# Ten-stage forward pass mixing feed-forward, state-space and attention layers, 256 tokens

A Trainium2 kernel in raw Bass, and a series of changes to it. Each change is traced through the code, then its result is given.

SP streams weight chunks into three `raw` slots; ScalarE rounds each to a high part, VectorE subtracts to get the low part, and the tensor engine multiplies high and low parts into PSUM. Each stage begins with a norm: GpSimd squares and sums `h`, the tensor engine's `stats` sums over partitions, and ScalarE takes the result into `rstd`, or into `rtok` for the token-major stages moba, ab and mla. In those three stages ScalarE evacuates each projected row into one of two `tk` buffers or into `vtok`, or both; a row in `tk` GpSimd and VectorE normalise and rotate where its entry in `TOK` says so, the tensor engine transposes it and ScalarE copies it out. Each engine runs its own program in order, and counted semaphores such as `wlo_ready`, `w_used` and `rowt` order the engines against each other.

## The inputs

The reference program's inputs, by name, type and shape:

~~~text
x: float32 [1, 256, 1024]
ffn_norm: float32 [2, 2, 1024]
ffn_w_gate: float32 [2, 2, 1024, 2816]
ffn_w_up: float32 [2, 2, 1024, 2816]
ffn_w_down: float32 [2, 2, 2816, 1024]
mix_norm: float32 [2, 1024]
s5_w_in: float32 [1, 1024, 1024]
s5_a_re: float32 [1, 64, 64]
s5_a_im: float32 [1, 64, 64]
s5_log_dt: float32 [1, 64]
s5_b_re: float32 [1, 64, 64, 16]
s5_b_im: float32 [1, 64, 64, 16]
s5_c_re: float32 [1, 64, 16, 64]
s5_c_im: float32 [1, 64, 16, 64]
s5_d: float32 [1, 1024]
s5_w_glu: float32 [1, 1024, 1024]
s5_w_out: float32 [1, 1024, 1024]
moba_w_qkv: float32 [1, 1024, 3072]
moba_q_norm: float32 [1, 128]
moba_k_norm: float32 [1, 128]
moba_w_out: float32 [1, 1024, 1024]
norm_mix_g_2: float32 [2, 1024]
norm_mlp_g_2: float32 [2, 1024]
ab_w_in_2: float32 [1, 1024, 2304]
a_q_norm_g_2: float32 [1, 64]
a_k_norm_g_2: float32 [1, 64]
ab_w_out_2: float32 [1, 1024, 1024]
rel_bias_2: float32 [32, 8]
c_w_down_2: float32 [1, 1024, 416]
c_q_norm_g_2: float32 [1, 256]
c_kv_norm_g_2: float32 [1, 128]
c_w_uq_2: float32 [1, 256, 1536]
c_w_ukv_2: float32 [1, 128, 2048]
c_w_out_2: float32 [1, 1024, 1024]
mlp_w1_2: float32 [2, 1024, 4096]
mlp_w2_2: float32 [2, 4096, 1024]
final_norm_g_2: float32 [1024]
~~~

## The kernel

This version passes the check below. Parts that the changes do not touch are left out, as marked.

~~~python
from contextlib import ExitStack
import numpy as np
import concourse.bass as bass
from concourse import mybir
ALU = mybir.AluOpType
ACT = mybir.ActivationFunctionType
AX = mybir.AxisListType
F32 = mybir.dt.float32
F32R = mybir.dt.float32r
BF16 = mybir.dt.bfloat16
P = 128
T = 256
TT = T // P
D = 1024
KT = D // P
CH = 2048
EPS = 1e-6
NSLOT = 3
FFN_IT = 2816 // (2 * P)
MLP_IT = 4096 // (2 * P)
BODY = 6
NP_S5 = 32
NC = T // 2
NEG = -1e30
PI = 3.1415925
STAGES = [("ffn0", 3 * FFN_IT), ("s5", 12), ("ffn1", 3 * FFN_IT), ("ffn2", 3 * FFN_IT), ("moba", 16),
          ("ffn3", 3 * FFN_IT), ("ab", 13), ("mlp0", 2 * MLP_IT), ("mla", 9), ("mlp1", 2 * MLP_IT)]
FIRST = {}
N_CHUNKS = 0
# ... lines 30 to 32 left out
NORM_OF = {name: k for k, (name, _) in enumerate(STAGES)}
BEFORE = {}
# ... lines 35 to 40 left out
N_NORMS = len(STAGES) + 1
C_GAIN = 0
C_SD = C_GAIN + N_NORMS * KT
C_A = C_SD + KT
C_ID = C_A + 3 * NP_S5
C_RM = C_ID + P
C_RC = C_RM + 2 * TT * 16
C_RA = C_RC + 2 * TT * 16
C_END = C_RA + 2 * TT * 32
G_MQ, G_MK, G_AQ, G_AK, G_CQ, G_CKV, G_END = 0, 128, 256, 320, 384, 640, 768
def build(nc, wstream, xT, params, tgain, s5b, s5c, causal, onehot, logn, relb, out, scratch):
    ctx = ExitStack()
    sems = {}
    def S(name):
        if name not in sems:
            sems[name] = ctx.enter_context(nc.semaphore(name))
        return sems[name]
    at = [16512]
    def sb(name, shape, dt=F32, where=None):
        size = (2 if dt == BF16 else 4) * int(np.prod(shape[1:]))
        off = at[0] if where is None else where
# ... lines 62 to 64 left out
    with ctx:
# ... lines 66 to 76 left out
        WB = 4 * 2 * NC * 4
# ... lines 78 to 95 left out
        BT = sb("BT", [P, 32, P])
        CL = sb("CL", [P, 2, 2, NP_S5, 32])
        K0 = sb("K0", [P, KT, P])
        LB = sb("LB", [P, 2, 2, NP_S5, 32])
# ... lines 100 to 141 left out
        ps = ctx.enter_context(nc.psum_tensor("ps", [P, 8, 512], F32))
        block = ctx.enter_context(nc.Block())
        ident = par[:, C_ID:C_ID + P]
        def gain(k, j):
            return par[:, C_GAIN + k * KT + j:C_GAIN + k * KT + j + 1]
        def rope(c, n):
            v = par[:, c:c + 2 * TT * n].rearrange("p (a t n) -> p a t n", a=2, t=TT)
            return v[:, 0], v[:, 1]
        def at_iter(base, per, i):
            return base if i is None else i * per + base
# ... lines 152 to 159 left out
        def bank2(b):
            return ps[:, b, :].rearrange("p (m t) -> p m t", m=2)
# ... lines 162 to 167 left out
        Q = {n: sm[:, i, :] for i, n in enumerate(names)}
        a_re = par[:, C_A:C_A + NP_S5]
        a_im = par[:, C_A + NP_S5:C_A + 2 * NP_S5]
        log_dt = par[:, C_A + 2 * NP_S5:C_A + 3 * NP_S5]
        def row(dst, W=256, norm=None, rope=None, v=None, dup=False, rev=False):
            return dict(dst=dst, W=W, norm=norm, rope=rope, v=v, dup=dup, rev=rev)
        def reversed_tiles(v):
            return v.rearrange("p m (t c) -> p (m t) c", t=TT)[:, :, ::-1]
        RM, RA, RC = (C_RM, 16), (C_RA, 32), (C_RC, 16)
        TOK = {
            "moba": [row(None, v=(0, 256, 256 * q)) for q in range(4)]
            + [row(("q", 2 * q), norm=(2, 128, G_MQ), rope=(0, 2, 128, *RM)) for q in range(4)]
            + [row(("k", 2 * q), norm=(2, 128, G_MK), rope=(0, 2, 128, *RM)) for q in range(4)],
            "ab": [row(("q", 2 * q), norm=(4, 64, G_AQ), rope=(0, 4, 64, *RA)) for q in range(2)]
            + [row(("k", 0), W=128, norm=(2, 64, G_AK), rope=(0, 2, 64, *RA), v=(128, 128, 0), dup=True)]
            + [row(("q", 4 + 2 * q), rev=True) for q in range(2)] + [row(("k", 2 + 2 * q)) for q in range(2)]
            + [row(None, v=(0, 256, 128 + 256 * q)) for q in range(2)],
            "mla": [row(("cq", 0), norm=(1, 256, G_CQ)),
                    row(("ckv", 0), W=160, norm=(1, 128, G_CKV), rope=(128, 1, 32, *RC))],
        }
        for st, rows in TOK.items():
            for q, c in enumerate(rows):
                c["q"] = q
# ... lines 191 to 193 left out
        HEADS = {
# ... lines 195 to 222 left out
        def tk_ready(st, c):
            if c["rope"]:
                return S(st + "_roped"), c["n_rope"] + 1
            if c["norm"]:
                return S(st + "_normed"), normed_upto(st, c)
            return S(st + "_tk"), 2 * c["n_dst"] + 2
        def evacuated(st, c):
            if c["v"]:
                return S(st + "_evac"), sum(x["v"] is not None for x in TOK[st][:c["q"] + 1])
            return S(st + "_tk"), 2 * c["n_dst"] + 2
        def normed_upto(st, c):
            return sum(TT * x["norm"][0] for x in TOK[st][:c["q"] + 1] if x["norm"])
        def token_major(k):
            return k < len(STAGES) and STAGES[k][0] in TOK
        @block.sync
        def _(sp):
            def load(n, i, slot):
                if i is not None or n >= NSLOT:
                    sp.wait_ge(S("wlo_ready"), at_iter(n - NSLOT + 1, NSLOT, i))
                src = wstream[n] if i is None else wstream[bass.ds(i * NSLOT + n, 1)].rearrange("o p c -> (o p) c")
                sp.dma_start(raw[:, slot, :], src).then_inc(S(f"raw_landed{slot}"), 16)
            sp.dma_start(par[:, :], params).then_inc(S("par_loaded"), 16)
            sp.dma_start(h[:, :, :], xT.rearrange("(k p) t -> p k t", p=P)).then_inc(S("x_loaded"), 16)
            for n in range(NSLOT):
                load(n, None, n)
            with sp.Fori(0, N_CHUNKS // NSLOT - 1) as i:
                for n in range(NSLOT):
                    load(NSLOT + n, i, n)
            sp.wait_ge(S("wlo_ready"), N_CHUNKS - NSLOT + 1)
            sp.dma_start(raw[:, N_CHUNKS % NSLOT, :], wstream[0]).then_inc(S(f"raw_landed{N_CHUNKS % NSLOT}"), 16)
            sp.wait_ge(S("out_ready"), KT)
            sp.dma_start(out.rearrange("(k p) t -> p k t", p=P), h[:, :, :]).then_inc(S("out_stored"), 16)
            sp.wait_ge(S("out_stored"), 16)
        @block.gpsimd
        def _(pool):
            n_chain = [0]
            def chain(ins):
                n_chain[0] += 1
                ins.then_inc(S("pool_chain"), 1)
                pool.wait_ge(S("pool_chain"), n_chain[0])
            def norm_scale(k):
                for b in range(4):
                    if k == 0:
                        pool.wait_ge(S("x_loaded"), 16)
                    else:
                        pool.wait_ge(S("h_ready"), 4 * (k - 1) + b + 1)
                    hb = h[:, 2 * b:2 * b + 2, :]
                    chain(pool.tensor_tensor(sq[:, 2 * b:2 * b + 2, :], hb, hb, ALU.mult))
                    if b:
                        chain(pool.tensor_tensor(sq[:, 0:2, :], sq[:, 0:2, :], sq[:, 2 * b:2 * b + 2, :], ALU.add))
                    else:
                        chain(pool.tensor_tensor(sq[:, 0, :], sq[:, 0, :], power[:, 2:3].to_broadcast([P, T]), ALU.add))
                pool.tensor_tensor(sq[:, 0, :], sq[:, 0, :], sq[:, 1, :], ALU.add).then_inc(S("ss_summed"), 1)
                if token_major(k):
                    pool.wait_ge(S("ms_copied"), [n for n in range(k + 1) if token_major(n)].index(k) + 1)
                    pool.tensor_tensor(rtok[:, :], rtok[:, :], power[:, 0:1].to_broadcast([P, TT]), ALU.pow)\
                        .then_inc(S("rtok_ready"), 1)
            def token_rows(st, _):
                for c in TOK[st]:
                    if not c["dst"]:
                        continue
                    b = c["n_dst"] % 2
                    if c["norm"]:
                        hn, w, _g = c["norm"]
                        pool.wait_ge(S(st + "_tk"), 2 * c["n_dst"] + 2)
                        src = tk[b][:, :, 0:hn * w]
                        pool.tensor_tensor(tsq[b][:, :, 0:hn * w], src, src, ALU.mult).then_inc(S(st + "_sq"), 1)
                        pool.wait_ge(S(st + "_red"), c["n_norm"] + 1)
                        ms = tred[b][:, :, 0:hn]
                        chain(pool.tensor_scalar(ms, ms, 1.0 / w, EPS, ALU.mult, ALU.add))
                        pool.tensor_tensor(trr[b][:, :, 0:hn], ms,
                                           power[:, 0:1].unsqueeze(2).to_broadcast([P, TT, hn]), ALU.pow)\
                            .then_inc(S(st + "_root"), 1)
                    if c["rope"]:
                        c0, hn, w, table, half = c["rope"]
                        pool.wait_ge(S(st + "_normed"), normed_upto(st, c))
                        cos, sin = rope(table, half)
                        x = tk[b][:, :, c0:c0 + hn * w].rearrange("p t (h d) -> p t h d", h=hn)
                        rope_steps(pool, chain, x, tsq[b][:, :, :].rearrange("p t c -> p (t c)"), cos, sin, half)
                        if c["dup"]:
                            for t in range(TT):
                                chain(pool.tensor_copy(
                                    tsq[b][:, t, :].rearrange("p (v e d) -> p v e d", v=2, e=2),
                                    tk[b][:, t, 0:128].rearrange("p (v d) -> p v d", v=2).unsqueeze(2)
                                    .to_broadcast([P, 2, 2, 64])))
                        if c["dst"][0] == "ckv":
                            chain(pool.memset(krp[:, :, 0:64], 0.0))
                            chain(pool.tensor_copy(krp[:, :, 64:96], tk[b][:, :, 128:160]))
                        pool.nop().then_inc(S(st + "_roped"), 1)
# ... lines 312 to 395 left out
            norm_scale(4)
            token_rows("moba", pool)
            normalise("moba")
            norm_scale(5)
            pool.dma_start(rb[:, :], relb).then_inc(S("rb_loaded"), 16)
            pool.dma_start(oh[:, :], onehot).then_inc(S("rb_loaded"), 16)
            pool.dma_start(lgn[:, :], logn).then_inc(S("rb_loaded"), 16)
            norm_scale(6)
            pool.wait_ge(S("bvec_ready"), 1)
            pool.dma_start(scratch, bvec[:, :]).then_inc(S("bvec_stored"), 16)
            pool.wait_ge(S("bvec_stored"), 16)
            for hd in range(8):
                dst = biasA[:, hd, :] if hd < 5 else biasB[:, hd - 5, :]
                src = bass.AP(scratch.tensor, hd * 512, [[1, P], [1, 384]])
                pool.dma_start(dst, src).then_inc(S("bias_loaded"), 16)
            token_rows("ab", pool)
            normalise("ab")
            norm_scale(7)
            norm_scale(8)
            token_rows("mla", pool)
            normalise("mla")
            norm_scale(9)
            norm_scale(10)
        @block.tensor
        def _(pe):
# ... lines 421 to 426 left out
            def chunk_ready(n, i):
                pe.wait_ge(S("wlo_ready"), at_iter(n + 1, BODY, i))
            def proj(n, i, bank, operand=None, wait_k=None):
                ohi, olo = operand or (xhi, xlo)
                slot = n % NSLOT
                chunk_ready(n, i)
                for m in range(2):
                    for k in range(KT):
                        if m == 0 and wait_k:
                            pe.wait_ge(*wait_k(k))
                        w = slice(m * P, (m + 1) * P)
                        last = mm3(half_bank(bank, m), whi_b[slot][:, k, w], wlo_b[slot][:, k, w],
                                   ohi[:, k, :], olo[:, k, :], k == 0, k == KT - 1)
                last.then_inc(S("w_used"), 1)
            def proj_tok(n, bank, W, wait_k=None):
                slot = n % NSLOT
                chunk_ready(n, None)
                for tt in range(TT):
                    for k in range(KT):
                        if tt == 0 and wait_k:
                            pe.wait_ge(*wait_k(k))
                        t = slice(tt * P, (tt + 1) * P)
# ... lines 449 to 451 left out
            def x_wait(k_norm):
                return lambda k: (S("xlo_ready"), KT * k_norm + k + 1)
            def stats(k, tok=False):
                pe.wait_ge(S("ss_summed"), k + 1)
                if k == 0:
                    pe.wait_ge(S("ones_set"), 2)
                if tok:
                    for tt in range(TT):
                        last = mm(ps[:, 7, tt:tt + 1], sq[:, 0, tt * P:(tt + 1) * P], ones[:, 0:1], True, True)
                else:
                    last = mm(ps[:, 7, 0:T], ones[:, :], sq[:, 0, :], True, True)
                last.then_inc(S("ss_done"), 1)
# ... lines 464 to 499 left out
            def mlp(st):
                F, k = FIRST[st], NORM_OF[st]
                proj(F, None, 4, wait_k=x_wait(k))
                start_stage(k)
                zero_acc()
                stats(k)
                with pe.Fori(0, (MLP_IT - 1) // 3) as i:
                    for u in range(3):
                        n = F + 1 + 2 * u
                        pe.wait_ge(S("up_scaled"), at_iter(BEFORE[st]["us"] + 1 + u, 3, i))
                        proj(n, i, 4 + (1 + u) % 3)
                        down(st, n + 1, u, i, u)
                down(st, F + 2 * MLP_IT - 1, MLP_IT - 1, None, (MLP_IT - 1) % 3, final=True)
            def s5():
# ... lines 514 to 531 left out
                last.then_inc(S("s5_bT"), 1)
                start_stage(k)
                pe.wait_ge(S("s5_k0"), 4)
                pe.wait_ge(S("s5_bt"), 8)
                for q in range(4):
                    if q == 3:
                        pe.wait_ge(S("root_ready"), 2)
                    proj(F + q, None, 4 + q, wait_k=x_wait(k) if q == 0 else None)
                    if q == 0:
                        stats(k)
                def drive(j):
                    if j == 0:
                        pe.wait_ge(S("s5_u"), 4)
# ... lines 545 to 580 left out
            def transposes(st, c):
                n = c["n_dst"]
                b, bank = n % 2, 2 + n % 2
                pe.wait_ge(*tk_ready(st, c))
                if n >= 2:
                    pe.wait_ge(S(st + "_rowT"), n - 1)
                src = tsq[b] if c["dup"] else tk[b]
                for m in range(2):
                    for t in range(TT):
                        if c["dst"][0] == "ckv" and m == 1:
                            o, x = ps[0:96, bank, T + t * P:T + (t + 1) * P], krp[:, t, :]
                        else:
                            o, x = ps[:, bank, m * T + t * P:m * T + (t + 1) * P], src[:, t, m * P:(m + 1) * P]
                        last = pe.transpose(o, x, ident)
                last.then_inc(S(st + "_rowt"), 1)
            def project_rows(st):
                F, k = FIRST[st], NORM_OF[st]
                start_stage(k)
                rows = TOK[st]
                waiting = []
                for c in rows:
                    q = c["q"]
                    if q >= 3:
                        pe.wait_ge(*evacuated(st, rows[q - 3]))
                    proj_tok(F + q, 4 + q % 3, c["W"] + (c["v"][1] if c["v"] and c["dst"] else 0),
                             wait_k=x_wait(k) if q == 0 else None)
                    if q == 0:
                        stats(k, tok=True)
                    if len(waiting) == 2:
                        transposes(st, waiting.pop(0))
                    if c["dst"]:
                        waiting.append(c)
                for c in waiting:
                    transposes(st, c)
            def attention(st, o_banks):
                F, hs = FIRST[st], HEADS[st]
                n = len(hs)
                def turn(s):
                    pe.wait_ge(S(st + "_pn"), s + 1)
# ... lines 620 to 626 left out
                def pv(s):
                    hd = hs[s]
                    pe.wait_ge(S(st + "_ptc"), s + 1)
                    if hd["tile"] >= 2:
                        pe.wait_ge(S(st + "_olo"), hd["tile"] - 1)
                    o = ps[hd["row"]:hd["row"] + hd["dv"], 4 + hd["tile"] % 2, 0:T]
                    for kt in range(TT):
# ... lines 634 to 648 left out
                else:
                    pe.wait_ge(S(st + "_rowT"), sum(c["dst"] is not None for c in TOK[st]))
                    pe.wait_ge(S(st + "_evac"), sum(c["v"] is not None for c in TOK[st]))
                for s in range(n + 3):
                    if s < n:
# ... lines 654 to 665 left out
            def mla_up():
                F = FIRST["mla"] + 2
# ... lines 668 to 722 left out
            ffn("ffn3")
            pe.wait_ge(S("h_ready"), 4 * NORM_OF["ab"])
            dilated_rows()
            project_rows("ab")
# ... lines 727 to 735 left out
        def _(act):
            def split_hi(n, i=None):
                slot = n % NSLOT
                act.wait_ge(S(f"raw_landed{slot}"), at_iter(16 * (n // NSLOT + 1), 16 * BODY // NSLOT, i))
                if i is not None or n >= NSLOT:
                    act.wait_ge(S("w_used"), at_iter(n - NSLOT + 1, BODY, i))
                act.copy(whi[:, slot, :], raw[:, slot, :]).then_inc(S("whi_ready"), 1)
            def x_high(k):
                if k == 0:
                    act.wait_ge(S("x_loaded"), 16)
                    act.wait_ge(S("par_loaded"), 16)
                for j in range(KT):
                    if k:
                        act.wait_ge(S("h_ready"), 4 * (k - 1) + j // 2 + 1)
                    act.activation(xhi[:, j, :], h[:, j, :], ACT.Copy, scale=gain(k, j)).then_inc(S("xhi_ready"), 1)
            def out_projection(st, F):
                for q in range(3):
                    split_hi(F + q + 2)
                x_high(NORM_OF[st] + 1)
                split_hi(F + 5)
            def root(k):
                act.wait_ge(S("ss_done"), k + 1)
                if token_major(k):
                    act.copy(rtok[:, :], ps[:, 7, 0:TT]).then_inc(S("ms_copied"), 1)
                else:
                    act.activation(rstd[:, :], ps[:, 7, 0:T], ACT.Sqrt).then_inc(S("root_ready"), 1)
            def silu(st, i0, i):
                act.wait_ge(S("gate_scaled"), at_iter(BEFORE[st]["gs"] + i0 + 1, 2, i))
                act.activation(gs[:, :, :], gs[:, :, :], ACT.Silu).then_inc(S("gate_activated"), 1)
            def hidden(st, i0, i, b, per, n_old):
                act.wait_ge(S("hidden_ready"), at_iter(BEFORE[st]["hid"] + i0 + 1, per, i))
                if n_old is not None:
                    act.wait_ge(S("w_used"), at_iter(n_old + 1, BODY, i))
                act.copy(hid_hi(b), us[:, :, :]).then_inc(S("hidden_hi_ready"), 1)
            def ffn(st):
                F = FIRST[st]
                split_hi(F + 2)
                split_hi(F + 3)
                root(NORM_OF[st])
                silu(st, 0, None)
                hidden(st, 0, None, 0, 2, None)
                with act.Fori(0, (FFN_IT - 1) // 2) as i:
                    for u in range(2):
                        c = F + 2 + 3 * u
                        split_hi(c + 2, i)
# ... lines 781 to 783 left out
                        split_hi(c + 4, i)
                x_high(NORM_OF[st] + 1)
                split_hi(F + 3 * FFN_IT + 1)
            def mlp(st):
                F = FIRST[st]
                split_hi(F + 2)
                root(NORM_OF[st])
                hidden(st, 0, None, 0, 3, None)
                with act.Fori(0, (MLP_IT - 1) // 3) as i:
                    for u in range(3):
                        c = F + 1 + 2 * u
                        split_hi(c + 2, i)
                        hidden(st, 1 + u, i, (1 + u) % 3, 3, F + 2 * (1 + u) - 4)
                        split_hi(c + 3, i)
                if st != "mlp1":
                    x_high(NORM_OF[st] + 1)
                    split_hi(F + 2 * MLP_IT + 1)
            def s5_angles():
# ... lines 802 to 806 left out
                act.activation(Q["s"], Q["r"], ACT.Sin).then_inc(S("s5_sin"), 1)
                act.activation(Q["sh"], Q["r"], ACT.Sin, scale=0.5).then_inc(S("s5_sin"), 1)
            def s5():
                F, k = FIRST["s5"], NORM_OF["s5"]
                for f in range(8):
                    act.wait_ge(S("s5_bT"), f + 1)
                    act.copy(BT[:, 4 * f:4 * f + 4, :], ps[:, 4 + f % 4, :].rearrange("p (a b) -> p a b", a=4))\
                        .then_inc(S("s5_bt"), 1)
                act.wait_ge(S("s5_bT"), 9)
                for r in range(4):
                    rows = slice(32 * r, 32 * r + 32)
                    act.copy(K0[rows, :, 32 * r:32 * r + 32],
                             ps[rows, 4, 0:256].rearrange("p (j c) -> p j c", j=KT)).then_inc(S("s5_k0"), 1)
                for q in range(4):
                    split_hi(F + 2 + q)
                    if q == 0:
                        root(k)
                for b in range(4):
                    act.wait_ge(S("s5_yd"), 2 * b + 2)
                    act.activation(sq[:, 2 * b:2 * b + 2, :], sq[:, 2 * b:2 * b + 2, :], ACT.Gelu_apprx_tanh)\
                        .then_inc(S("s5_g"), 1)
                for b in range(4):
                    act.wait_ge(S("s5_g"), b + 1)
                    act.copy(xhi[:, 2 * b:2 * b + 2, :], sq[:, 2 * b:2 * b + 2, :]).then_inc(S("s5_ghi"), 1)
                for q in range(4):
                    split_hi(F + 4 + q + 2)
# ... lines 833 to 836 left out
                    act.wait_ge(S("s5_us"), q + 1)
                    act.copy(yhi[:, 2 * q:2 * q + 2, :], us[:, :, :]).then_inc(S("s5_yhi"), 1)
                out_projection("s5", F + 8)
            def project_rows(st):
                F, k = FIRST[st], NORM_OF[st]
                waiting = []
                def evacuate(c):
                    q, bank = c["q"], 4 + c["q"] % 3
                    act.wait_ge(S("w_used"), F + q + 1)
                    if q == 0:
                        act.wait_ge(S("rtok_ready"), ("moba", "ab", "mla").index(st) + 1)
                    if c["dst"]:
                        n = c["n_dst"]
                        if n >= 2:
                            act.wait_ge(S(st + "_rowt"), n - 1)
                        for t in range(TT):
                            act.activation(tk[n % 2][:, t, 0:c["W"]], ps[:, bank, t * 256:t * 256 + c["W"]], ACT.Copy,
                                           scale=rtok[:, t:t + 1]).then_inc(S(st + "_tk"), 1)
                    if c["v"]:
                        c0, w, v0 = c["v"]
                        for t in range(TT):
                            last = act.activation(vtok[:, t, v0:v0 + w], ps[:, bank, t * 256 + c0:t * 256 + c0 + w],
                                                  ACT.Copy, scale=rtok[:, t:t + 1])
                        last.then_inc(S(st + "_evac"), 1)
                def turned(c):
                    n = c["n_dst"]
                    bank = 2 + n % 2
                    kind, i0 = c["dst"]
                    act.wait_ge(S(st + "_rowt"), n + 1)
                    if kind in "qk":
                        dst = (qT if kind == "q" else kT)[:, i0:i0 + 2, :]
                        if c["rev"]:
                            act.copy(dst.rearrange("p m (t c) -> p (m t) c", t=TT), reversed_tiles(bank2(bank)))\
                                .then_inc(S(st + "_rowT"), 1)
                        else:
                            act.copy(dst, bank2(bank)).then_inc(S(st + "_rowT"), 1)
                    elif kind == "cq":
                        act.copy(cqhi[:, :, :], bank2(bank)).then_inc(S("mla_cqhi"), 1)
                    else:
                        act.copy(ckhi[:, :], half_bank(bank, 0)).then_inc(S("mla_ckhi"), 1)
                        act.copy(kT[64:96, :, :], half_bank(bank, 1)[64:96].unsqueeze(1).to_broadcast([32, 16, T]))\
                            .then_inc(S("mla_kr"), 1)
                for q, c in enumerate(TOK[st]):
                    split_hi(F + q + 2)
                    if q == 0:
                        root(k)
                    evacuate(c)
                    if len(waiting) == 2:
                        turned(waiting.pop(0))
                    if c["dst"]:
                        waiting.append(c)
                for c in waiting:
                    turned(c)
            def attention(st):
                F, hs = FIRST[st], HEADS[st]
                n = len(hs)
                for s in range(n + 3):
                    if 0 <= s - 2 < n:
# ... lines 895 to 901 left out
                        else:
                            act.copy(pT[m % 2][:, :, :], bank2(2 + m % 2)).then_inc(S(st + "_ptc"), 1)
                    if 0 <= s - 3 < n:
                        m = s - 3
                        hd = hs[m]
                        if hd["row"] + hd["dv"] == P:
                            act.wait_ge(S(st + "_pv"), m + 1)
                            act.copy(yhi[:, hd["tile"], :], ps[:, 4 + hd["tile"] % 2, 0:T]).then_inc(S(st + "_ohi"), 1)
                    if s < n:
                        b, hd = s % 2, hs[s]
# ... lines 912 to 922 left out
            def mla_up():
                F = FIRST["mla"] + 2
                for g in range(2):
                    split_hi(F + g + 2)
                    act.wait_ge(S("w_used"), F + g + 1)
                    if g == 1:
                        act.wait_ge(S("mla_qt"), 4)
                    for tt in range(TT):
                        for half in range(2):
                            act.copy(qtok[:, tt, 4 * half:4 * half + 4, :],
                                     ps[:, 2 * tt + half, 0:384].rearrange("p (h d) -> p h d", h=4))\
                                .then_inc(S("mla_qtok"), 1)
                    for m in range(4):
                        act.wait_ge(S("mla_qt"), 4 * g + m + 1)
                        act.copy(qT[0:96, 8 * g + 2 * m:8 * g + 2 * m + 2, :], bank2(4 + m)[0:96])\
                            .then_inc(S("mla_qTc"), 1)
                split_hi(F + 4)
                for b in range(4):
                    act.wait_ge(S("mla_kn"), b + 1)
                    for hf in range(2):
                        act.copy(kT[0:64, 4 * b + hf:4 * b + hf + 3:2, :], bank2(b)[64 * hf:64 * hf + 64])\
                            .then_inc(S("mla_knc"), 1)
# ... lines 945 to 954 left out
            ffn("ffn3")
            project_rows("ab")
            attention("ab")
            mlp("mlp0")
            project_rows("mla")
            mla_up()
            attention("mla")
            mlp("mlp1")
            root(10)
        @block.vector
        def _(dve):
            n_chain = [0]
            def chain(ins):
                n_chain[0] += 1
                ins.then_inc(S("dve_chain"), 1)
                dve.wait_ge(S("dve_chain"), n_chain[0])
            def split_lo(n, i=None):
                slot = n % NSLOT
                dve.wait_ge(S("whi_ready"), at_iter(n + 1, BODY, i))
                dve.tensor_tensor(wlo[:, slot, :], raw[:, slot, :], whi[:, slot, :], ALU.subtract)\
                    .then_inc(S("wlo_ready"), 1)
            def x_low(k, j):
                dve.wait_ge(S("xhi_ready"), KT * k + j + 1)
                dve.scalar_tensor_tensor(out=xlo[:, j, :], in0=h[:, j, :], scalar=gain(k, j), in1=xhi[:, j, :],
                                         op0=ALU.mult, op1=ALU.subtract).then_inc(S("xlo_ready"), 1)
            def advance(k, scale, banks, landed, before, after):
                for b in range(4):
                    if b < 3:
# ... lines 983 to 985 left out
                    dve.scalar_tensor_tensor(out=hb, in0=bank2(banks[b]), scalar=scale, in1=hb, op0=ALU.mult,
                                             op1=ALU.add).then_inc(S("h_ready"), 1)
                    if k < N_NORMS - 1 and b:
                        x_low(k, 2 * b - 2)
                        x_low(k, 2 * b - 1)
                if k < N_NORMS - 1:
                    x_low(k, 6)
                    x_low(k, 7)
                    after()
            def inverse_root(k):
                n = sum(not token_major(i) for i in range(k + 1))
                dve.wait_ge(S("root_ready"), n)
                dve.reciprocal(rstd[:, :], rstd[:, :]).then_inc(S("rstd_ready"), 1)
                dve.wait_ge(S("rstd_ready"), n)
            def gate(st, i0, i, b, n_gate):
                dve.wait_ge(S("w_used"), at_iter(n_gate + 1, BODY, i))
                if i0 > 0:
                    dve.wait_ge(S("hidden_ready"), at_iter(BEFORE[st]["hid"] + i0, 2, i))
                dve.tensor_tensor(gs[:, :, :], bank2(4 + 2 * b), both(rstd[:, :]), ALU.mult)\
                    .then_inc(S("gate_scaled"), 1)
            def hidden(st, i0, i, b, per, n_up):
                dve.wait_ge(S("w_used"), at_iter(n_up + 1, BODY, i))
                swiglu = st.startswith("ffn")
                if i0 > 0:
                    dve.wait_ge(S("hidden_lo_ready"), at_iter(BEFORE[st]["hlo"] + i0, per, i))
                dve.tensor_tensor(us[:, :, :], bank2(5 + 2 * b if swiglu else 4 + b), both(rstd[:, :]), ALU.mult)\
                    .then_inc(S("up_scaled"), 1)
                dve.wait_ge(S("up_scaled"), at_iter(BEFORE[st]["us"] + i0 + 2, per, i))
                if swiglu:
                    dve.wait_ge(S("gate_activated"), at_iter(BEFORE[st]["gs"] + i0 + 1, per, i))
                    dve.tensor_tensor(us[:, :, :], us[:, :, :], gs[:, :, :], ALU.mult).then_inc(S("hidden_ready"), 1)
                else:
                    dve.scalar_tensor_tensor(out=us[:, :, :], in0=us[:, :, :], scalar=0.0, in1=us[:, :, :],
                                             op0=ALU.max, op1=ALU.mult).then_inc(S("hidden_ready"), 1)
                dve.wait_ge(S("hidden_hi_ready"), at_iter(BEFORE[st]["hhi"] + i0 + 1, per, i))
                dve.tensor_tensor(hid_lo(b), us[:, :, :], hid_hi(b), ALU.subtract).then_inc(S("hidden_lo_ready"), 1)
            def acc_landed(st, n):
                return lambda b: (S("acc_done"), BEFORE[st]["acc"] + b + 1) if b < 3 else (S("w_used"), n)
            def ffn(st):
                F, k = FIRST[st], NORM_OF[st]
                split_lo(F + 2)
                split_lo(F + 3)
                inverse_root(k)
                dve.nop().then_inc(S("up_scaled"), 1)
                gate(st, 0, None, 0, F)
                hidden(st, 0, None, 0, 2, F + 1)
                with dve.Fori(0, (FFN_IT - 1) // 2) as i:
                    for u in range(2):
                        c = F + 2 + 3 * u
# ... lines 1035 to 1038 left out
                        split_lo(c + 4, i)
                n = F + 3 * FFN_IT
                advance(k + 1, 0.5, range(4), acc_landed(st, n), lambda b: None, lambda: split_lo(n + 1))
            def mlp(st):
                F, k = FIRST[st], NORM_OF[st]
                split_lo(F + 2)
                inverse_root(k)
                dve.nop().then_inc(S("up_scaled"), 1)
                hidden(st, 0, None, 0, 3, F)
                with dve.Fori(0, (MLP_IT - 1) // 3) as i:
                    for u in range(3):
                        c = F + 1 + 2 * u
                        split_lo(c + 2, i)
                        hidden(st, 1 + u, i, (1 + u) % 3, 3, c)
                        split_lo(c + 3, i)
                n = F + 2 * MLP_IT
                advance(k + 1, 1.0, range(4), acc_landed(st, n), lambda b: None, lambda: split_lo(n + 1))
# ... lines 1056 to 1058 left out
            def s5_coefficients():
                TT_, TS = dve.tensor_tensor, dve.tensor_scalar
# ... lines 1061 to 1093 left out
                TS(Q["e2s"], Q["tB"], 2.0, None, ALU.mult).then_inc(S("s5_coefs"), 1)
            def s5():
                F, k = FIRST["s5"], NORM_OF["s5"]
                for q in range(4):
                    split_lo(F + 2 + q)
                    if q == 0:
                        inverse_root(k)
                    dve.wait_ge(S("w_used"), F + q + 1)
                    dve.tensor_tensor(sq[:, 2 * q:2 * q + 2, :], bank2(4 + q), both(rstd[:, :]), ALU.mult)\
                        .then_inc(S("s5_u"), 1)
                def turn_back(j):
                    b = j % 2
                    dve.wait_ge(S("s5_v"), j + 1)
# ... lines 1107 to 1157 left out
            def project_rows(st):
                F, k = FIRST[st], NORM_OF[st]
                for q, c in enumerate(TOK[st]):
                    split_lo(F + q + 2)
                    if not c["norm"]:
                        continue
                    hn, w, g = c["norm"]
                    b = c["n_dst"] % 2
                    if c["n_norm"] == 0 and st == "moba":
                        dve.wait_ge(S("tg_loaded"), 16)
                    dve.wait_ge(S(st + "_sq"), c["n_norm"] + 1)
                    dve.reduce_sum(tred[b][:, :, 0:hn],
                                   tsq[b][:, :, 0:hn * w].rearrange("p t (h d) -> p t h d", h=hn), AX.X)\
                        .then_inc(S(st + "_red"), 1)
                    dve.wait_ge(S(st + "_root"), c["n_norm"] + 1)
                    for t in range(TT):
                        for hd in range(hn):
                            x = tk[b][:, t, hd * w:(hd + 1) * w]
                            dve.scalar_tensor_tensor(out=x, in0=x, scalar=trr[b][:, t, hd:hd + 1], in1=tg[:, g:g + w],
                                                     op0=ALU.mult, op1=ALU.mult).then_inc(S(st + "_normed"), 1)
            def attention(st, o_banks):
                F, hs = FIRST[st], HEADS[st]
                n = len(hs)
                for s in range(n + 3):
                    if s < n:
# ... lines 1183 to 1187 left out
                        if hd["bias"] is not None:
                            if hd["n_bias"] == 0:
                                dve.wait_ge(S("mask_loaded" if st == "moba" else "bias_loaded"),
                                            16 if st == "moba" else 128)
                            for t in range(TT):
# ... lines 1193 to 1198 left out
                                dve.scalar_tensor_tensor(out=lg[b][:, t, :], in0=ps[:, b, t * T:(t + 1) * T],
                                                         scalar=hd["scale"], in1=add, op0=ALU.mult, op1=ALU.add)\
                                    .then_inc(S(st + "_lg"), 1)
                            dve.wait_ge(S(st + "_lg"), 2 * hd["n_bias"] + 2)
                            src = lg[b][:, :, :]
                        chain(dve.reduce_max(mx[b][:, :], src, AX.X))
# ... lines 1205 to 1212 left out
            def mla_up():
                F = FIRST["mla"] + 2
                dve.wait_ge(S("mla_cqhi"), 1)
                dve.tensor_tensor(cqlo[:, :, :], bank2(2), cqhi[:, :, :], ALU.subtract).then_inc(S("mla_cqlo"), 1)
                dve.wait_ge(S("mla_ckhi"), 1)
                dve.wait_ge(S("mla_kr"), 1)
                dve.tensor_tensor(cklo[:, :], half_bank(3, 0), ckhi[:, :], ALU.subtract).then_inc(S("mla_cklo"), 1)
                cos, sin = rope(C_RC, 16)
                for g in range(2):
                    split_lo(F + g + 2)
                    dve.wait_ge(S("mla_qtok"), 4 * g + 4)
                    rope_steps(dve, chain, qtok[:, :, :, 64:96], tsq[0][:, :, :].rearrange("p t c -> p (t c)"),
                               cos, sin, 16)
                    dve.nop().then_inc(S("mla_qroped"), 1)
                split_lo(F + 4)
                for tt in range(TT):
                    for half in range(2):
                        m = 2 * tt + half
                        if m < 3:
                            dve.wait_ge(S("mla_v"), m + 1)
                        else:
                            dve.wait_ge(S("w_used"), F + 3)
                        dve.tensor_copy(vtok[:, tt, 512 * half:512 * half + 512], ps[:, 4 + m, :])\
                            .then_inc(S("mla_vc"), 1)
# ... lines 1237 to 1250 left out
            dve.tensor_tensor(bvec[:, :], ps[0:8, 6, :], lgn[:, :], ALU.add).then_inc(S("bvec_ready"), 1)
            project_rows("ab")
            attention("ab", (6, 7, 0, 1))
            mlp("mlp0")
            project_rows("mla")
            mla_up()
            attention("mla", (6, 7, 0, 1))
            mlp("mlp1")
            inverse_root(10)
            for j in range(KT):
                dve.scalar_tensor_tensor(out=h[:, j, :], in0=h[:, j, :], scalar=gain(10, j), in1=rstd[:, :],
                                         op0=ALU.mult, op1=ALU.mult).then_inc(S("out_ready"), 1)
def by_feature(w, cols):
    k, n = w.shape
    return w.reshape(k // P, P, n // cols, cols).transpose(2, 1, 0, 3).reshape(n // cols, P, -1)
def by_rows(w):
    f, d = w.shape
    return w.reshape(f // (2 * P), 2, P, d).transpose(0, 2, 1, 3).reshape(f // (2 * P), P, 2 * d)
def widened(c):
# ... lines 1270 to 1272 left out
def interleaved(ups, down):
    out = []
    for i in range(len(down) + 1):
        if i < len(down):
            out += [u[i] for u in ups]
        if i > 0:
            out.append(down[i - 1])
    return np.stack(out)
# ... lines 1281 to 1294 left out
def kernel(**inputs):
    import concourse.bacc as bacc
    from concourse.bass_utils import run_bass_kernel_spmd
    a = {k: np.asarray(v) for k, v in inputs.items()}
    def swiglu(l, s):
        return interleaved([by_feature(a["ffn_w_gate"][l, s], 256), by_feature(a["ffn_w_up"][l, s], 256)],
                           by_rows(a["ffn_w_down"][l, s]))
    def mlp(l):
        return interleaved([by_feature(a["mlp_w1_2"][l], 256)], by_rows(a["mlp_w2_2"][l]))
    qkv = by_feature(a["moba_w_qkv"][0], 256)
    down = np.zeros((D, 512), np.float32)
    down[:, :416] = a["c_w_down_2"][0]
    ukv = a["c_w_ukv_2"][0].reshape(P, 16, 2, 64).transpose(0, 2, 1, 3).reshape(1, P, CH)
    wstream = np.concatenate([
        swiglu(0, 0),
        by_feature(a["s5_w_in"][0], 256), by_feature(a["s5_w_glu"][0], 256), by_feature(a["s5_w_out"][0], 256),
        swiglu(0, 1), swiglu(1, 0),
        qkv[8:12], qkv[0:8], by_feature(a["moba_w_out"][0], 256),
        swiglu(1, 1),
        by_feature(a["ab_w_in_2"][0], 256), by_feature(a["ab_w_out_2"][0], 256),
        mlp(0),
        by_feature(down, 256), widened(by_feature(a["c_w_uq_2"][0], 768)), ukv, by_feature(a["c_w_out_2"][0], 256),
        mlp(1)])
    assert wstream.shape == (N_CHUNKS, P, CH), wstream.shape
    f, m = a["ffn_norm"], a["mix_norm"]
    gains = np.stack([f[0, 0], m[0], f[0, 1], f[1, 0], m[1], f[1, 1], a["norm_mix_g_2"][0], a["norm_mlp_g_2"][0],
# ... lines 1321 to 1347 left out
    args = [nc.dram_tensor("in_" + n, v.shape, F32, kind="ExternalInput").ap() for n, v in arrays.items()]
    out = nc.dram_tensor("out_hT", (D, T), F32, kind="ExternalOutput").ap()
    scratch = nc.dram_tensor("bias_rows", (8, 512), F32, kind="Internal").ap()
# ... lines 1351 to 1354 left out
~~~

## The check

Each version is built for the chip and then run in the instruction-level simulator with its race detector on. The run must end, and the outputs must be finite and agree with the reference within bounds. A version can fail by a data race (a PSUM bank conflict among them), a semaphore race, a deadlock, NaN or inf, wrong values, a read of memory that it has not written, or a refusal by the build. The simulator fills memory that was never written with NaN and refuses most reads of bytes that still belong to an earlier tile.

## Change 1, to the kernel above

~~~diff
--- before.py
+++ after.py
@@ -175,9 +175,9 @@
             return v.rearrange("p m (t c) -> p (m t) c", t=TT)[:, :, ::-1]
         RM, RA, RC = (C_RM, 16), (C_RA, 32), (C_RC, 16)
         TOK = {
-            "moba": [row(None, v=(0, 256, 256 * q)) for q in range(4)]
-            + [row(("q", 2 * q), norm=(2, 128, G_MQ), rope=(0, 2, 128, *RM)) for q in range(4)]
-            + [row(("k", 2 * q), norm=(2, 128, G_MK), rope=(0, 2, 128, *RM)) for q in range(4)],
+            "moba": [row(("q", 2 * q), norm=(2, 128, G_MQ), rope=(0, 2, 128, *RM)) for q in range(4)]
+            + [row(("k", 2 * q), norm=(2, 128, G_MK), rope=(0, 2, 128, *RM)) for q in range(4)]
+            + [row(None, v=(0, 256, 256 * q)) for q in range(4)],
             "ab": [row(("q", 2 * q), norm=(4, 64, G_AQ), rope=(0, 4, 64, *RA)) for q in range(2)]
             + [row(("k", 0), W=128, norm=(2, 64, G_AK), rope=(0, 2, 64, *RA), v=(128, 128, 0), dup=True)]
             + [row(("q", 4 + 2 * q), rev=True) for q in range(2)] + [row(("k", 2 + 2 * q)) for q in range(2)]
@@ -284,10 +284,7 @@
                     b = c["n_dst"] % 2
                     if c["norm"]:
                         hn, w, _g = c["norm"]
-                        pool.wait_ge(S(st + "_tk"), 2 * c["n_dst"] + 2)
-                        src = tk[b][:, :, 0:hn * w]
-                        pool.tensor_tensor(tsq[b][:, :, 0:hn * w], src, src, ALU.mult).then_inc(S(st + "_sq"), 1)
-                        pool.wait_ge(S(st + "_red"), c["n_norm"] + 1)
+                        pool.wait_ge(S(st + "_sq"), c["n_norm"] + 1)
                         ms = tred[b][:, :, 0:hn]
                         chain(pool.tensor_scalar(ms, ms, 1.0 / w, EPS, ALU.mult, ALU.add))
                         pool.tensor_tensor(trr[b][:, :, 0:hn], ms,
@@ -403,12 +400,12 @@
             norm_scale(6)
             pool.wait_ge(S("bvec_ready"), 1)
             pool.dma_start(scratch, bvec[:, :]).then_inc(S("bvec_stored"), 16)
+            token_rows("ab", pool)
             pool.wait_ge(S("bvec_stored"), 16)
             for hd in range(8):
                 dst = biasA[:, hd, :] if hd < 5 else biasB[:, hd - 5, :]
                 src = bass.AP(scratch.tensor, hd * 512, [[1, P], [1, 384]])
                 pool.dma_start(dst, src).then_inc(S("bias_loaded"), 16)
-            token_rows("ab", pool)
             normalise("ab")
             norm_scale(7)
             norm_scale(8)
@@ -849,6 +846,15 @@
                         n = c["n_dst"]
                         if n >= 2:
                             act.wait_ge(S(st + "_rowt"), n - 1)
+                        if c["norm"]:
+                            hn, w, _g = c["norm"]
+                            for t in range(TT):
+                                for hd in range(hn):
+                                    last = act.activation(
+                                        tsq[n % 2][:, t, hd * w:(hd + 1) * w],
+                                        ps[:, bank, t * 256 + hd * w:t * 256 + (hd + 1) * w], ACT.Square,
+                                        scale=rtok[:, t:t + 1], accum_out=tred[n % 2][:, t, hd:hd + 1])
+                            last.then_inc(S(st + "_sq"), 1)
                         for t in range(TT):
                             act.activation(tk[n % 2][:, t, 0:c["W"]], ps[:, bank, t * 256:t * 256 + c["W"]], ACT.Copy,
                                            scale=rtok[:, t:t + 1]).then_inc(S(st + "_tk"), 1)
@@ -881,7 +887,7 @@
                     if q == 0:
                         root(k)
                     evacuate(c)
-                    if len(waiting) == 2:
+                    if len(waiting) == 2 or (waiting and not c["dst"]):
                         turned(waiting.pop(0))
                     if c["dst"]:
                         waiting.append(c)
@@ -1165,11 +1171,8 @@
                     b = c["n_dst"] % 2
                     if c["n_norm"] == 0 and st == "moba":
                         dve.wait_ge(S("tg_loaded"), 16)
-                    dve.wait_ge(S(st + "_sq"), c["n_norm"] + 1)
-                    dve.reduce_sum(tred[b][:, :, 0:hn],
-                                   tsq[b][:, :, 0:hn * w].rearrange("p t (h d) -> p t h d", h=hn), AX.X)\
-                        .then_inc(S(st + "_red"), 1)
                     dve.wait_ge(S(st + "_root"), c["n_norm"] + 1)
+                    dve.wait_ge(S(st + "_tk"), 2 * c["n_dst"] + 2)
                     for t in range(TT):
                         for hd in range(hn):
                             x = tk[b][:, t, hd * w:(hd + 1) * w]
@@ -1301,7 +1304,6 @@
                            by_rows(a["ffn_w_down"][l, s]))
     def mlp(l):
         return interleaved([by_feature(a["mlp_w1_2"][l], 256)], by_rows(a["mlp_w2_2"][l]))
-    qkv = by_feature(a["moba_w_qkv"][0], 256)
     down = np.zeros((D, 512), np.float32)
     down[:, :416] = a["c_w_down_2"][0]
     ukv = a["c_w_ukv_2"][0].reshape(P, 16, 2, 64).transpose(0, 2, 1, 3).reshape(1, P, CH)
@@ -1309,7 +1311,7 @@
         swiglu(0, 0),
         by_feature(a["s5_w_in"][0], 256), by_feature(a["s5_w_glu"][0], 256), by_feature(a["s5_w_out"][0], 256),
         swiglu(0, 1), swiglu(1, 0),
-        qkv[8:12], qkv[0:8], by_feature(a["moba_w_out"][0], 256),
+        by_feature(a["moba_w_qkv"][0], 256), by_feature(a["moba_w_out"][0], 256),
         swiglu(1, 1),
         by_feature(a["ab_w_in_2"][0], 256), by_feature(a["ab_w_out_2"][0], 256),
         mlp(0),
~~~

The change computes moba, ab and mla squared sums on ScalarE during `evacuate`, moves moba's value rows and weight chunks last, calls `turned` sooner on rows without `dst`, and runs `token_rows("ab", pool)` before the bias loads. Two things are to be checked: whether `tsq` and `tred` are free when `ACT.Square` rewrites them, and whether every `turned` wait on `rowt` can be met by `transposes`.

For `n >= 2` the squares follow `act.wait_ge(S(st + "_rowt"), n - 1)`, so row `n - 2`, which used the same `tsq` and `tred` buffers, has been transposed. That transposition waits on `tk_ready`: `_roped` comes after `rope_steps` used `tsq`, and the `_normed` before it comes after `_root`, raised by the `ALU.pow` that reads `tred`. Rows 0 and 1 wait on `w_used` for a projection issued behind earlier stages' transposes, and the Trainium skill's TensorE page says matmuls complete in program order. VectorE's `_tk` wait covers the copies behind the squares.

The moba rows are now q, k, v, as the chunks are stored. ScalarE turns row 7 at q = 9, needing `rowt` at 8; its `transposes` follows projection 11. Projections 10 and 11 need `split_hi` of `F + 10` and `F + 11` and the evacuation of rows 7 and 8, all issued ahead of that `turned`. VectorE's `split_lo` of the same two chunks stands behind its work on row 7, which needs no `turned` of row 7. In ab, row 6 is turned behind the last evacuation. VectorE awaits the bias loads in `attention`, behind `project_rows`, so the earlier `token_rows` closes no circle.

Verdict: it passes the check.

Result: the version passed the check.

## Change 2, to the kernel above

This one passes the check and is taken as given; a later change starts from it.

~~~diff
--- before.py
+++ after.py
@@ -232,8 +232,9 @@
             return S(st + "_tk"), 2 * c["n_dst"] + 2
         def normed_upto(st, c):
             return sum(TT * x["norm"][0] for x in TOK[st][:c["q"] + 1] if x["norm"])
-        def token_major(k):
-            return k < len(STAGES) and STAGES[k][0] in TOK
+        def mean_square(k):
+            tok = k < len(STAGES) and STAGES[k][0] in TOK
+            return (rtok[:, :], ps[:, 7, 0:TT]) if tok else (rstd[:, :], ps[:, 7, 0:T])
         @block.sync
         def _(sp):
             def load(n, i, slot):
@@ -273,10 +274,10 @@
                     else:
                         chain(pool.tensor_tensor(sq[:, 0, :], sq[:, 0, :], power[:, 2:3].to_broadcast([P, T]), ALU.add))
                 pool.tensor_tensor(sq[:, 0, :], sq[:, 0, :], sq[:, 1, :], ALU.add).then_inc(S("ss_summed"), 1)
-                if token_major(k):
-                    pool.wait_ge(S("ms_copied"), [n for n in range(k + 1) if token_major(n)].index(k) + 1)
-                    pool.tensor_tensor(rtok[:, :], rtok[:, :], power[:, 0:1].to_broadcast([P, TT]), ALU.pow)\
-                        .then_inc(S("rtok_ready"), 1)
+                pool.wait_ge(S("ms_copied"), k + 1)
+                r = mean_square(k)[0]
+                pool.tensor_tensor(r, r, power[:, 0:1].to_broadcast(list(r.shape)), ALU.pow)\
+                    .then_inc(S("rstd_ready"), 1)
             def token_rows(st, _):
                 for c in TOK[st]:
                     if not c["dst"]:
@@ -535,7 +536,7 @@
                 pe.wait_ge(S("s5_bt"), 8)
                 for q in range(4):
                     if q == 3:
-                        pe.wait_ge(S("root_ready"), 2)
+                        pe.wait_ge(S("rstd_ready"), k + 1)
                     proj(F + q, None, 4 + q, wait_k=x_wait(k) if q == 0 else None)
                     if q == 0:
                         stats(k)
@@ -753,12 +754,10 @@
                     split_hi(F + q + 2)
                 x_high(NORM_OF[st] + 1)
                 split_hi(F + 5)
-            def root(k):
+            def copy_mean_square(k):
                 act.wait_ge(S("ss_done"), k + 1)
-                if token_major(k):
-                    act.copy(rtok[:, :], ps[:, 7, 0:TT]).then_inc(S("ms_copied"), 1)
-                else:
-                    act.activation(rstd[:, :], ps[:, 7, 0:T], ACT.Sqrt).then_inc(S("root_ready"), 1)
+                dst, src = mean_square(k)
+                act.copy(dst, src).then_inc(S("ms_copied"), 1)
             def silu(st, i0, i):
                 act.wait_ge(S("gate_scaled"), at_iter(BEFORE[st]["gs"] + i0 + 1, 2, i))
                 act.activation(gs[:, :, :], gs[:, :, :], ACT.Silu).then_inc(S("gate_activated"), 1)
@@ -771,7 +770,7 @@
                 F = FIRST[st]
                 split_hi(F + 2)
                 split_hi(F + 3)
-                root(NORM_OF[st])
+                copy_mean_square(NORM_OF[st])
                 silu(st, 0, None)
                 hidden(st, 0, None, 0, 2, None)
                 with act.Fori(0, (FFN_IT - 1) // 2) as i:
@@ -787,7 +786,7 @@
             def mlp(st):
                 F = FIRST[st]
                 split_hi(F + 2)
-                root(NORM_OF[st])
+                copy_mean_square(NORM_OF[st])
                 hidden(st, 0, None, 0, 3, None)
                 with act.Fori(0, (MLP_IT - 1) // 3) as i:
                     for u in range(3):
@@ -820,7 +819,7 @@
                 for q in range(4):
                     split_hi(F + 2 + q)
                     if q == 0:
-                        root(k)
+                        copy_mean_square(k)
                 for b in range(4):
                     act.wait_ge(S("s5_yd"), 2 * b + 2)
                     act.activation(sq[:, 2 * b:2 * b + 2, :], sq[:, 2 * b:2 * b + 2, :], ACT.Gelu_apprx_tanh)\
@@ -844,7 +843,7 @@
                     q, bank = c["q"], 4 + c["q"] % 3
                     act.wait_ge(S("w_used"), F + q + 1)
                     if q == 0:
-                        act.wait_ge(S("rtok_ready"), ("moba", "ab", "mla").index(st) + 1)
+                        act.wait_ge(S("rstd_ready"), k + 1)
                     if c["dst"]:
                         n = c["n_dst"]
                         if n >= 2:
@@ -879,7 +878,7 @@
                 for q, c in enumerate(TOK[st]):
                     split_hi(F + q + 2)
                     if q == 0:
-                        root(k)
+                        copy_mean_square(k)
                     evacuate(c)
                     if len(waiting) == 2:
                         turned(waiting.pop(0))
@@ -960,7 +959,7 @@
             mla_up()
             attention("mla")
             mlp("mlp1")
-            root(10)
+            copy_mean_square(10)
         @block.vector
         def _(dve):
             n_chain = [0]
@@ -992,11 +991,6 @@
                     x_low(k, 6)
                     x_low(k, 7)
                     after()
-            def inverse_root(k):
-                n = sum(not token_major(i) for i in range(k + 1))
-                dve.wait_ge(S("root_ready"), n)
-                dve.reciprocal(rstd[:, :], rstd[:, :]).then_inc(S("rstd_ready"), 1)
-                dve.wait_ge(S("rstd_ready"), n)
             def gate(st, i0, i, b, n_gate):
                 dve.wait_ge(S("w_used"), at_iter(n_gate + 1, BODY, i))
                 if i0 > 0:
@@ -1025,7 +1019,7 @@
                 F, k = FIRST[st], NORM_OF[st]
                 split_lo(F + 2)
                 split_lo(F + 3)
-                inverse_root(k)
+                dve.wait_ge(S("rstd_ready"), k + 1)
                 dve.nop().then_inc(S("up_scaled"), 1)
                 gate(st, 0, None, 0, F)
                 hidden(st, 0, None, 0, 2, F + 1)
@@ -1042,7 +1036,7 @@
             def mlp(st):
                 F, k = FIRST[st], NORM_OF[st]
                 split_lo(F + 2)
-                inverse_root(k)
+                dve.wait_ge(S("rstd_ready"), k + 1)
                 dve.nop().then_inc(S("up_scaled"), 1)
                 hidden(st, 0, None, 0, 3, F)
                 with dve.Fori(0, (MLP_IT - 1) // 3) as i:
@@ -1097,7 +1091,7 @@
                 for q in range(4):
                     split_lo(F + 2 + q)
                     if q == 0:
-                        inverse_root(k)
+                        dve.wait_ge(S("rstd_ready"), k + 1)
                     dve.wait_ge(S("w_used"), F + q + 1)
                     dve.tensor_tensor(sq[:, 2 * q:2 * q + 2, :], bank2(4 + q), both(rstd[:, :]), ALU.mult)\
                         .then_inc(S("s5_u"), 1)
@@ -1256,7 +1250,7 @@
             mla_up()
             attention("mla", (6, 7, 0, 1))
             mlp("mlp1")
-            inverse_root(10)
+            dve.wait_ge(S("rstd_ready"), N_NORMS)
             for j in range(KT):
                 dve.scalar_tensor_tensor(out=h[:, j, :], in0=h[:, j, :], scalar=gain(10, j), in1=rstd[:, :],
                                          op0=ALU.mult, op1=ALU.mult).then_inc(S("out_ready"), 1)
~~~

## Change 3, on top of change 2

~~~diff
--- before.py
+++ after.py
@@ -818,8 +818,6 @@
                              ps[rows, 4, 0:256].rearrange("p (j c) -> p j c", j=KT)).then_inc(S("s5_k0"), 1)
                 for q in range(4):
                     split_hi(F + 2 + q)
-                    if q == 0:
-                        copy_mean_square(k)
                 for b in range(4):
                     act.wait_ge(S("s5_yd"), 2 * b + 2)
                     act.activation(sq[:, 2 * b:2 * b + 2, :], sq[:, 2 * b:2 * b + 2, :], ACT.Gelu_apprx_tanh)\
@@ -877,8 +875,6 @@
                             .then_inc(S("mla_kr"), 1)
                 for q, c in enumerate(TOK[st]):
                     split_hi(F + q + 2)
-                    if q == 0:
-                        copy_mean_square(k)
                     evacuate(c)
                     if len(waiting) == 2:
                         turned(waiting.pop(0))
@@ -959,7 +955,6 @@
             mla_up()
             attention("mla")
             mlp("mlp1")
-            copy_mean_square(10)
         @block.vector
         def _(dve):
             n_chain = [0]
~~~

The change removes the calls of `copy_mean_square` from `s5`, `project_rows` and the end of the ScalarE program, leaving those in `ffn` and `mlp`. Two things are to be checked: whether `ms_copied` still reaches `k + 1` for every `norm_scale(k)`, and whether `rstd` and `rtok` hold each norm's own mean square when `ALU.pow` reads them.

`norm_scale(k)` waits for `ms_copied` at `k + 1`, and each `copy_mean_square` adds 1. The call in `ffn0` gives 1. The next norm is that of s5, `k = 1`, where GpSimd needs 2, but ScalarE's `s5` no longer copies. The next call left stands in `ffn("ffn1")`.

GpSimd stops in `norm_scale(1)`, so `rstd_ready` stays at 1. VectorE waits for 2 in `s5` ahead of `s5_u`, and the tensor engine waits for 2 at `q == 3`. `ffn0` has 33 chunks, so s5 holds chunks 33 to 44; projections 33 to 35 leave `w_used` at 36. ScalarE stands in `s5` at its `s5_yd` wait, and even behind that line `split_hi(39)` needs `w_used` at 37. The copy in `ffn1` stands behind `split_hi(47)`, which needs 45. That needs projection 36, which needs `rstd_ready` at 2, which needs the copy: the circle is closed.

At the second place, `rstd` would never receive norm 1's mean square, nor `rtok` any, but GpSimd is parked before the `ALU.pow` could read them.

Verdict: it deadlocks.

Result: the version deadlocked.

~~~text
DeadlockException: Deadlock detected!
simulate(): machine quiescent with 25 timeline(s) still parked — deadlock:
  core 0 I-10356: parked on SemWait { wait: SyncWait { sync_type: semaphore, id: 105, ant_name: Some("wlo_ready"), wait_mode: sem_ge_reg, wait_value: None, wait_reg: Some("SP_tmp_141") }, receive_overhead_ns: 0 }
  core 0 I-1827: parked on SemWait { wait: SyncWait { sync_type: semaphore, id: 112, ant_name: Some("rstd_ready"), wait_mode: sem_ge_imm, wait_value: Some(2), wait_reg: None }, receive_overhead_ns: 12 }
  core 0 I-386: parked on SemWait { wait: SyncWait { sync_type: semaphore, id: 111, ant_name: Some("ms_copied"), wait_mode: sem_ge_imm, wait_value: Some(2), wait_reg: None }, receive_overhead_ns: 35 }
[cut]
~~~

## Change 4, to the kernel above

~~~diff
--- before.py
+++ after.py
@@ -1301,7 +1301,6 @@
                            by_rows(a["ffn_w_down"][l, s]))
     def mlp(l):
         return interleaved([by_feature(a["mlp_w1_2"][l], 256)], by_rows(a["mlp_w2_2"][l]))
-    qkv = by_feature(a["moba_w_qkv"][0], 256)
     down = np.zeros((D, 512), np.float32)
     down[:, :416] = a["c_w_down_2"][0]
     ukv = a["c_w_ukv_2"][0].reshape(P, 16, 2, 64).transpose(0, 2, 1, 3).reshape(1, P, CH)
@@ -1309,7 +1308,7 @@
         swiglu(0, 0),
         by_feature(a["s5_w_in"][0], 256), by_feature(a["s5_w_glu"][0], 256), by_feature(a["s5_w_out"][0], 256),
         swiglu(0, 1), swiglu(1, 0),
-        qkv[8:12], qkv[0:8], by_feature(a["moba_w_out"][0], 256),
+        by_feature(a["moba_w_qkv"][0], 256), by_feature(a["moba_w_out"][0], 256),
         swiglu(1, 1),
         by_feature(a["ab_w_in_2"][0], 256), by_feature(a["ab_w_out_2"][0], 256),
         mlp(0),
~~~

The change streams the moba `by_feature` weight chunks into `wstream` in their stored order instead of placing chunks 8 to 11 before chunks 0 to 7. Two things are to be checked: whether chunk `F + q` carries the weights that row `q` of `TOK["moba"]` expects, and whether `wstream` keeps the chunk count and stage offsets that `FIRST` and `N_CHUNKS` assume.

Row `q` of moba is projected by `proj_tok(F + q, ...)`, so it uses the chunk at position `q` of the stage. `TOK["moba"]` lists rows 0 to 3 as `row(None, v=(0, 256, 256 * q))`, rows 4 to 7 as "q" and rows 8 to 11 as "k". The removed `qkv[8:12], qkv[0:8]` served that list: stored chunks 8 to 11 are values, 0 to 3 queries and 4 to 7 keys.

In stored order, rows 0 to 3 multiply by query weights and fill `vtok`. Rows 4 to 7 multiply by key weights, take the gain at `G_MQ` and land in `qT`. Rows 8 to 11 multiply by value weights, take the gain at `G_MK` and the rotation, and land in `kT`. All three operands of the moba attention are exchanged.

The stage still has 12 such chunks and 4 for `moba_w_out`, the 16 in `STAGES`, so the assert on `wstream.shape` holds and later stages keep their offsets. No wait depends on the weights, so the run ends, with outputs computed from the wrong projections.

Verdict: it gives wrong values.

Result: the version gave wrong values.

~~~text
output 0 (1, 256, 1024): relative error 1.193e+00 (under 2e-2 is asked for); farthest at (0, 52, 19): 6.012922286987305 for -9.246476173400879
~~~

## Change 5, on top of change 1

~~~diff
--- before.py
+++ after.py
@@ -603,7 +603,7 @@
                              wait_k=x_wait(k) if q == 0 else None)
                     if q == 0:
                         stats(k, tok=True)
-                    if len(waiting) == 2:
+                    if len(waiting) == 2 or (waiting and not c["dst"]):
                         transposes(st, waiting.pop(0))
                     if c["dst"]:
                         waiting.append(c)
~~~

The change lets the tensor engine's `project_rows` issue `transposes` on a row without `dst` when only one row waits, rather than after the loop. Two things are to be checked: whether the `tk_ready` and `rowT` waits of that `transposes` can be met without a later projection, and whether its order agrees with the order in which ScalarE's `turned` waits on `rowt`.

In the version it starts from, moba rows 0 to 7 have `dst` and rows 8 to 11 do not. At row 8 the list holds rows 6 and 7, so row 6 is transposed there either way. At row 9 it holds row 7 alone, and its `transposes` now comes here rather than behind projection 11. It waits for `moba_roped` at 8 and `moba_rowT` at 6. ScalarE evacuates row 7 in its iteration 7, needing `w_used` at `F + 8`; VectorE normalises it in its own iteration 7, and GpSimd rotates it. `turned` of row 5 is also in ScalarE's iteration 7, with its `transposes` issued at row 7. Projections 10 and 11 are not needed.

ScalarE pops its list by the same condition, turning row 6 at q = 8 and row 7 at q = 9. Its `evacuate` of row 9 needs projection 9, which the tensor engine issues ahead of the transposes of row 7, so `rowt` reaches 8. In ab the condition differs only at row 8, the last, where the transposes follow at once anyway; in mla every row has `dst`.

Verdict: it passes the check.

Result: the version passed the check.
